# A change to a kernel

A Trainium2 kernel in raw Bass. Each change is traced through the code before it is run; then its result is given, and at the end why.

## The inputs

From the reference program:

~~~python
D_MODEL = 1024
BATCH = 1
SEQ = 512
DEPTH = 1
ATTN_WIDTH = D_MODEL // 2
ATTN_HEAD_DIM = 64
ATTN_QK_DIM = ATTN_HEAD_DIM // 2
ATTN_HEADS = ATTN_WIDTH // ATTN_HEAD_DIM
POOL_WIDTH = D_MODEL // 4
POOL_WINDOWS = (2, 4, 8, 16)
POOL_GROUPS = len(POOL_WINDOWS)
POOL_GROUP_DIM = POOL_WIDTH // POOL_GROUPS
CONV_WIDTH = D_MODEL // 4
CONV_GROUPS = 4
CONV_K = 3
MIX_WIDTH = ATTN_WIDTH + POOL_WIDTH + CONV_WIDTH
IN_WIDTH = 3 * ATTN_WIDTH + POOL_WIDTH + 3 * CONV_WIDTH
D_FF = ((8 * D_MODEL // 3 + 255) // 256) * 256
Q_BLOCK = 128
EPS = 1e-6
N_MEM = 256
BLOCK = 128
FOX_HEADS = 8
FOX_HD = 64
SWA_HEADS = 8
SWA_KV_HEADS = 2
SWA_HD = 64
WINDOW = 128
MEM_HEADS = 4
MEM_HD = 128
N_BRANCH = 3
PEER_HEADS = 8
N_KEYS = 128
N_EXPERTS = N_KEYS * N_KEYS
PEER_QD = 256
PEER_TOPK = 16
PEER_CHUNK = 128
NEG_INF = -1e30
FOX_W = FOX_HEADS * FOX_HD
SWA_W = SWA_HEADS * SWA_HD
SWA_KV_W = SWA_KV_HEADS * SWA_HD
MEM_W = MEM_HEADS * MEM_HD
_drawn_inputs = setup_inputs
def setup_inputs(seed=0):
    out = dict(first_inputs(seed))
    for name, value in second_inputs(seed + 1).items():
        if name != "x":
            out[name + "_2"] = value
    return out
def setup_inputs(seed=0):
    import zlib
    import numpy as np
    out = dict(_drawn_inputs(seed))
    spreads = {}
    factors = {'lambda_q1': 8.0,
     'lambda_k1': 8.0,
     'lambda_q2': 5.238,
     'lambda_k2': 8.0,
     'norm1_g_2': 5.862,
     'b_gate_2': 8.0,
     'fox_q_g_2': 8.0,
     'fox_k_g_2': 8.0,
     'swa_q_g_2': 8.0,
     'swa_k_g_2': 8.0,
     'swa_sinks_2': 37.2,
     'mem_norm_g_2': 8.0,
     'mem_q_g_2': 8.0,
     'mem_k_g_2': 8.0,
     'norm2_g_2': 40.035}
    for name, (base, spread) in spreads.items():
        noise = np.random.default_rng([zlib.crc32(name.encode()), seed]).standard_normal(out[name].shape)
        drawn = base * np.exp(spread * noise) if base else spread * noise
        out[name] = jnp.asarray(drawn.astype(out[name].dtype))
    for name, factor in factors.items():
        out[name] = (out[name] * factor).astype(out[name].dtype)
    return out
~~~

## The kernel

This version passes the check below. Parts that the changes do not touch are left out, as marked.

~~~python
from contextlib import ExitStack
import concourse.bass as bass
from concourse import mybir
P = 128
T = 512
QT = T // P
D = 1024
KD = D // P
DFF = 2816
FT = DFF // P
# ... lines 11 to 17 stand in the diff
MEM_HEADS = 4
KEYS = 128
TOPK = 16
CANDS = TOPK + 7 * 8 + 8
EPS = 1e-6
NEG_INF = -1e30
LAMBDA_INIT = 0.2
SLAB = 2048
PARTS = 4
PART = SLAB // PARTS
N_ADA = 6 * D // 256
ADA_FIRST = 8
# ... lines 30 to 35 stand in the diff
GT = 64
TD = T - P
GB = TD // GT
HOTS = 8
U_PICKS = 10
U_BLOCKS = ((8, 0), (8, 0), (8, 0), (8, 0), (8, 0), (4, 2))
assert HEADS + U_PICKS + sum(a + b for a, b in U_BLOCKS) == PAIRS and len(U_BLOCKS) == GB and GB % 2 == 0
U_AT = HEADS + U_PICKS
HOT_AT = N_MID + U_AT
SLOTS = 128
DOTS, DOT_TOKENS = 2, 5
assert SLOTS * DOT_TOKENS == (TD - GT) * DOTS
U_GOT, V_GOT = 6, 8
STORES = 8
V_GATHERS = SLOTS // PAIRS
V_AHEAD = 3
F32 = mybir.dt.float32
F32R = mybir.dt.float32r
U32 = mybir.dt.uint32
I32 = mybir.dt.int32
ALU = mybir.AluOpType
ACT = mybir.ActivationFunctionType
AX = mybir.AxisListType.X
COLS = [("b_ada", 48), ("g_mix", 8), ("g_subln", 4), ("pool_scale", 2), ("conv", 6), ("g_ffn", 8),
        ("g_final", 8), ("g_norm1", 8), ("b_gate", 24), ("g_fox_q", 1), ("g_fox_k", 1), ("g_swa_q", 1),
        ("g_swa_k", 1), ("g_mem", 8), ("g_mem_q", 1), ("g_mem_k", 1), ("g_norm2", 8), ("b_forget", 1),
        ("sinks", 8), ("lambda", 128), ("w_forget", 64), ("w_pool", 128)]
COL_AT = {}
N_COLS = 0
for _name, _width in COLS:
    COL_AT[_name] = (N_COLS, N_COLS + _width)
    N_COLS += _width
TABLES = [("ident", 128), ("mean_all", 128), ("mean_64", 128), ("mean_128", 128), ("distance", 896),
          ("pool_recip", 1024), ("causal", 128), ("swa_distance", 256), ("swa_mask", 256), ("iota", 128),
          ("iota16", 16)]
TABLE_AT = {}
N_TABLE = 0
for _name, _width in TABLES:
# ... lines 74 to 83 left out
def build(nc, x_in, stream, cols_in, tables_in, mem_in, keys_in, u_rows, v_rows, out):
    g_dram = nc.dram_tensor("gates_dram", [GB, P, KEYS, GT], F32, kind="Internal").ap()
    gelu_dram = nc.dram_tensor("gelu_dram", [PAIRS, P, 2, TD], F32, kind="Internal").ap()
    with ExitStack() as ctx:
# ... lines 88 to 125 left out
        bank = [two_banks[i // 2][:, 512 * (i % 2):512 * (i % 2) + 512] for i in range(8)]
# ... lines 127 to 140 left out
        S = [at(512 * i, 512) for i in range(8)]
# ... lines 142 to 193 left out
        v_first = (N_ADA + N_MID + PAIRS) % 2
# ... lines 195 to 230 left out
        values_used = sem("values_used")
# ... lines 232 to 249 left out
            "first": (X, T, lambda k: gs[:, 0, k:k + 1], lambda k: mod[:, k:k + 1], "A"),
            "ffn": (X, T, lambda k: gs[:, 1, k:k + 1], lambda k: mod[:, 24 + k:25 + k], "A"),
            "final": (X, T, lambda k: c_("g_final", k), None, None),
            "second": (X, T, lambda k: c_("g_norm1", k), None, "A"),
            "mem": (mem_t, MEM, lambda k: c_("g_mem", k), None, "B"),
            "peer": (X, T, lambda k: c_("g_norm2", k), None, "A"),
        }
        HEAD_NORMS = {
            "subln": ([Ot[:, i, :] for i in range(4)], T, mean_64, lambda i: small[:, 8 + i:9 + i]),
            "fox_q": ([Qt[:, i, :] for i in range(4)], T, mean_64, lambda i: small[:, 16:17]),
            "fox_k": ([Kt[:, i, :] for i in range(4)], T, mean_64, lambda i: c_("g_fox_k")),
            "swa_q": ([Qt[:, i, :] for i in range(4)], T, mean_64, lambda i: small[:, 17:18]),
            "swa_k": ([Kt[:, 0, :]], T, mean_64, lambda i: c_("g_swa_k")),
            "mem_q": ([Qt[:, i, :] for i in range(4)], T, mean_128, lambda i: small[:, 18:19]),
            "mem_k": ([mem_kt[:, i, :] for i in range(4)], MEM, mean_128, lambda i: c_("g_mem_k")),
        }
        def att(kind):
            if kind == "diff":
                return dict(heads=HEADS, parts=2, k0=lambda q: 0, k1=lambda q: QT,
                            q=lambda h, p: (Qt[64 * (h % 2) + 32 * p:64 * (h % 2) + 32 * p + 32, h // 2, :]),
                            k=lambda h, p: (Kt[64 * (h % 2) + 32 * p:64 * (h % 2) + 32 * p + 32, h // 2, :]),
                            v=lambda h, j: V[:, j, HD * h:HD * h + HD], m=HD,
                            o=lambda h: (64 * (h % 2), h // 2, Ot))
            if kind == "fox":
                return dict(heads=HEADS, parts=1, k0=lambda q: 0, k1=lambda q: q + 1,
                            q=lambda h, p: Qt[64 * (h % 2):64 * (h % 2) + 64, h // 2, :],
                            k=lambda h, p: Kt[64 * (h % 2):64 * (h % 2) + 64, h // 2, :],
                            v=lambda h, j: V[:, j, HD * h:HD * h + HD], m=HD,
                            o=lambda h: (64 * (h % 2), h // 2, Ot))
            if kind == "swa":
                return dict(heads=HEADS, parts=1, k0=lambda q: max(q - 1, 0), k1=lambda q: q + 1,
                            q=lambda h, p: Qt[64 * (h // 4):64 * (h // 4) + 64, h % 4, :],
                            k=lambda h, p: Kt[64 * (h // 4):64 * (h // 4) + 64, 0, :],
                            v=lambda h, j: V[:, j, HD * (h // 4):HD * (h // 4) + HD], m=HD,
                            o=lambda h: (64 * (h // 4), h % 4, Ot))
            return dict(heads=MEM_HEADS, parts=1, k0=lambda q: 0, k1=lambda q: MEM // P,
                        q=lambda h, p: Qt[:, h, :], k=lambda h, p: mem_kt[:, h, :],
                        v=lambda h, j: mem_v[:, j, P * h:P * h + P], m=P, o=lambda h: (0, h, mem_o))
# ... lines 288 to 294 stand in the diff
        def p_place(kind, u, p, turn0):
            if kind == "diff":
                return at(17316 + 512 * (u % 2), 512) if p else S[2 + u % 2]
            return bank[6 + (turn0 + u) % 2][:, :]
        L_SLOTS = {_kind: [S[0], S[1]] for _kind in BRANCHES}
        L_SLOTS["diff"] = [S[0], S[1], at(12288, 512), at(12800, 512)]
        recip_counts = at(512 * 6, 1024)
        ada_places = [at(4096 + SLAB * i, SLAB) for i in range(4)] + \
            [t[:, 4 * i:4 * i + 4, :].rearrange("p a b -> p (a b)") for t in (B_plain, B_lo_plain) for i in range(2)] + \
            [at(12288 + SLAB * i, SLAB) for i in range(2)]
        c_psum = two_banks[3][:, :]
        def ada_turn(s):
            return ADA_PLACE[:s].count(ADA_PLACE[s])
        def whole_bank(name, k):
            return bank[(2 if name == "first" else 6) + k % 2]
        tile_signal = []
        def head_root(b, i):
            return bank[(6, 7, 5 - b, 4 + b)[i]]
        @block.sync
        def _(sp):
            base = N_ADA + N_MID + PAIRS
            sp.dma_start(c_row, cols_in[:, N_COLS:N_COLS + D]).then_inc(c_loaded, 16)
            def load_slab(w):
                sp.dma_start(raw[:, w % 2, :], stream[N_ADA + w, :, :]).then_inc(slab_loaded[w % 2], 16)
            def load_ada(s):
                place = ADA_PLACE[s]
                sp.dma_start(ada_places[place], stream[s, :, :]).then_inc(ada_loaded[place], 16)
            for s in range(ADA_FIRST):
                if s == ADA_FIRST - 2:
                    load_slab(0)
                load_ada(s)
# ... lines 326 to 333 stand in the diff
                    if s in (21, 22):
                        sp.wait_ge(diff_ready, 1)
                    else:
                        before = max(n for n in range(s) if ADA_PLACE[n] == ADA_PLACE[s])
# ... lines 338 to 344 stand in the diff
            for w in range(base - N_ADA - tail, base - N_ADA):
                sp.wait_ge(slab_split, w - 1)
                load_slab(w)
            def value_slab(s, j):
                slot = (base + j) % 2
                sp.wait_ge(slab_split, s + (j + base - N_ADA - 1))
                sp.dma_start(raw[:, slot, :], stream[s + (base + j), :, :]).then_inc(slab_loaded[slot], 16)
            def gelus_of(s, d):
                for j in range(2):
                    sp.wait_ge(gelu_stored[j], s * 8 + (16 * d + 16))
                sp.dma_start(gelu_in[:, d, :].rearrange("p (s x) -> p s x", s=2),
                             gelu_dram[s + 2 * d:s + 2 * d + 2, :, :, :].rearrange("s p i t -> p s (i t)"))\
                    .then_inc(pair_loaded[d], 16)
            def gates_of(s, d):
                sp.dma_start(g_in[:, d, :].rearrange("p (q x) -> p q x", q=GB),
                             g_dram[:, :, 2 * s + 4 * d:2 * s + 4 * d + 4, :].rearrange("q p e t -> p q (e t)"))\
                    .then_inc(pair_loaded[d], 16)
            for j in range(2):
                value_slab(0, j)
            sp.wait_ge(g_stored[0], 8 * STORES * GB)
            for d in range(2):
                gelus_of(0, d)
            sp.wait_ge(g_stored[1], 8 * STORES * GB)
            gates_of(0, 0)
            for s in range(2, PAIRS, 2):
                value_slab(s, 0)
                if s == 2:
                    gates_of(0, 1)
                if s + 2 < PAIRS:
                    n, d = (s + 2) // 4 * 4, (s + 2) // 2 % 2
                    if n:
                        sp.wait_ge(act_ready, n + 2 * d - 2)
                        gelus_of(n, d)
                        gates_of(n, d)
                value_slab(s, 1)
            for n, q in enumerate((QT - 1, *range(QT - 1))):
                sp.wait_ge(x_done, 2 * n + 2)
                sp.dma_start(out[P * q:P * q + P, :], y_tok[:, q, :]).then_inc(stored, 16)
            sp.wait_ge(stored, 16 * QT)
        @block.gpsimd
        def _(pool):
# ... lines 386 to 418 left out
            with pool.Fori(2, IN_PARTS - 1, 2) as s:
# ... lines 420 to 438 left out
            assert n_u == SLOTS
# ... lines 440 to 454 left out
            assert n_v == SLOTS
        @block.tensor
        def _(pe):
            take = Taken(pe).take
            at_ = {"slab": 0, "lin": 0, "work": 0, "turn": 0, "values": 0}
# ... lines 460 to 470 left out
            def lin_done(last, b):
                ready_in[b] += 1
                tile_signal.append((lin_ready[b], ready_in[b]))
                last.then_inc(lin_ready[b], 1)
            def slab_done(last):
                tile_signal.append((slab_used, at_["slab"]))
                last.then_inc(slab_used, 1)
# ... lines 478 to 489 left out
            def slab():
# ... lines 491 to 493 left out
                return (N_ADA + s) % 2
# ... lines 495 to 506 left out
            def features_on_partitions(which, n_slabs, kts=KD, n=T, beside=iter(())):
                for _ in range(n_slabs):
                    slot = slab()
                    for m in range(2):
# ... lines 511 to 513 left out
                        lin_done(last, b) if m == 0 else slab_done(last)
                        next(beside, None)
            def behind_split(which, ks=range(KD), waits=range(KD), n_slabs=1, stride=256, ahead=None):
# ... lines 517 to 519 left out
                for k in ks:
# ... lines 521 to 524 left out
                    for i, b in enumerate(banks):
# ... lines 526 to 530 left out
                        if k == ks[-1]:
                            if i % per_slab < per_slab - 1:
                                lin_done(last, b)
                            else:
                                tile_signal.append((slab_used, at_["slab"] - n_slabs + 1 + i // per_slab))
                                last.then_inc(slab_used, 1)
            def tokens_on_partitions(which, n_slabs, blocks, first=0, width=256, beside=iter(())):
                for _ in range(n_slabs):
                    if width == 256:
                        slot = slab()
                    else:
                        slot = (N_ADA + at_["slab"] - 1) % 2
                    for q in range(blocks):
# ... lines 544 to 546 left out
                        lin_done(last, b) if q < blocks - 1 else slab_done(last)
# ... lines 548 to 554 left out
                        for q in range(blocks):
                            last = mm(bank[4 + b][:, P * q:P * q + P], S[3 if last_tile else 4][:, P * q:P * q + P], mean_all,
                                      start=not last_tile and q == 0, stop=last_tile == 1, skip_group_check=True)
                    last.then_inc(work_ready[b], 1)
                    return b, blocks
                for k in range(KD):
                    take(norm_square)
                    for q in range(blocks):
                        last = mm(bank[4 + b][:, P * q:P * q + P], S[k % 4][:, P * q:P * q + P], mean_all,
                                  start=k == 0 and q == 0, stop=k == KD - 1, skip_group_check=True)
                    if k < 4:
                        last.then_inc(square_summed, 1)
                last.then_inc(work_ready[b], 1)
                return b, blocks
            def norm_spread(b, blocks):
                take(root_inverted)
                for q in range(blocks):
                    last = mm(bank[4 + b][:, P * q:P * q + P], roots[:, q:q + 1].to_broadcast([P, P]), ident,
                              start=q == 0, stop=True, skip_group_check=True)
                last.then_inc(root_spread, 1)
            def norm(name):
                norm_spread(*norm_sums(name))
            def keep_clock(n, to):
                for _ in range(n):
                    mm(to, mean_all, tab[:, :], start=True, stop=True, skip_group_check=True)
            def head_norm(*names):
                def mean_of(g, mean, n):
                    take(square_ready)
                    b = work()
                    mm(bank[4 + b][:, 0:n], mean, S[g % 2][:, 0:n], start=True, stop=True).then_inc(work_ready[b], 1)
                g = 0
                for name in names:
                    tiles, n, mean, _ = HEAD_NORMS[name]
                    for _ in tiles:
                        yield mean_of(g, mean, n)
                        g += 1
            out_part = {}
            def attention(kind):
# ... lines 593 to 600 stand in the diff
                        b = work()
                        mm(bank[4 + b][:, :], ident[0:HEADS, h:h + 1].to_broadcast([HEADS, P]), c_heads,
                           start=True, stop=True, skip_group_check=True).then_inc(work_ready[b], 1)
                    for p in range(a["parts"]):
                        b = work()
                        w = P * (a["k1"](q) - a["k0"](q))
                        if kind == "diff":
                            rows = slice(64 * (h % 2) + 32 * p, 64 * (h % 2) + 32 * p + 32)
                            queries, keys_ = act_tile("B", h // 2, P * q, P), (keys_split[:, 0, h // 2, :], keys_split[:, 1, h // 2, :])
                            product(bank[4 + b][:, :], [([x[rows, :] for x in queries], [x[rows, :] for x in keys_])])\
                                .then_inc(work_ready[b], 1)
                            continue
                        last = mm(bank[4 + b][:, 0:w], a["q"](h, p)[:, P * q:P * q + P],
                                  a["k"](h, p)[:, P * a["k0"](q):P * a["k1"](q)], start=True, stop=kind != "fox",
                                  skip_group_check=True)
                        if kind == "fox":
                            last = mm(bank[4 + b][:, w - P:w], ident, causal, start=False, stop=True,
                                      skip_group_check=True)
                        last.then_inc(work_ready[b], 1)
                def turns(u):
                    h, q = us[u]
                    take(p_ready)
                    b = turn()
                    for j in range(a["k1"](q) - a["k0"](q)):
                        last = pe.transpose(bank[6 + b][:, P * j:P * j + P], S[4 + u % 2][:, P * j:P * j + P], ident)
                    last.then_inc(turn_ready[b], 1)
                def values(u):
                    h, q = us[u]
# ... lines 629 to 634 stand in the diff
                        last = mm(bank[o_bank[h]][row:row + a["m"], P * q:P * q + P], a["v"](h, j),
# ... lines 636 to 645 stand in the diff
                        if k == 0:
                            gate["bank"] = lin()
                            if m % 2 == 0:
                                gate["slot"] = slab()
                        to = bank[gate["bank"]][:, :]
                        (lh, ll), (rh, rl) = w_tile(gate["slot"], 256 * k + P * (m % 2)), act_tile("A", k)
                        mm(to, lh, rh, start=k == 0, stop=False, skip_group_check=True)
# ... lines 653 to 666 stand in the diff
                            out_part["slot"] = slab()
                    to, m = bank[out_part["bank"]][:, :], OUT_TILES[j]
                    (lh, ll), (rh, rl) = w_tile(out_part["slot"], 512 * (k - 4) + P * (m % 4)), act_tile("B", k)
                    mm(to, lh, rh, start=k == 4, stop=False, skip_group_check=True)
                    mm(to, lh, rl, start=False, stop=False, skip_group_check=True)
                    last = mm(to, ll, rh, start=False, stop=k == KD - 1, skip_group_check=True)
                    if k == KD - 1:
                        slab_done(last) if j == 3 else lin_done(last, out_part["bank"])
# ... lines 675 to 682 stand in the diff
                        values(u - 3)
            take(const_loaded, 16 * 3)
            norm("first")
            for _ in range(HEAD_BUSY):
                mm(bank[0][:, :], mean_all, tab[:, :], start=True, stop=True, skip_group_check=True)
            behind_split("A")
            stage()
            features_on_partitions("A", 3)
            features_on_partitions("A", 4)
            pe.wait_ge(diff_ready, 1)
            for g in range(2):
                b = work()
                for r in range(2):
                    last = mm(bank[4 + b][64 * r:64 * r + 64, :], c_("w_pool", 64 * g, 64)[64 * r:64 * r + 64, :],
                              S[g][64 * r:64 * r + 64, :], start=True, stop=True, skip_group_check=True)
                last.then_inc(work_ready[b], 1)
            tokens_on_partitions("A", 2, QT)
            stage()
            attention("diff")
            stage()
            b = work()
            for i in range(4):
                take(square_ready)
                for q in range(QT):
                    last = mm(head_root(b, i)[:, P * q:P * q + P], S[i][:, P * q:P * q + P], mean_64,
                              start=q == 0, stop=True, skip_group_check=True)
                last.then_inc(heads_summed if i < 3 else work_ready[b], 1)
            def spread_heads():
                for i in range(4):
                    for q in range(QT):
                        for r in range(2):
                            at_head = 8 * i + 2 * q + r
                            if q + r == 0:
                                take(root_inverted)
                            last = mm(head_root(b, i)[HD * r:HD * r + HD, P * q:P * q + P],
                                      roots[:, at_head:at_head + 1].to_broadcast([P, HD]), ident,
                                      start=q == 0, stop=True, skip_group_check=True)
                    last.then_inc(root_spread, 1)
# ... lines 721 to 734 left out
            for k in range(4):
                take(lo_ready)
                for m in range(4):
                    last = output_tile(m, out_banks[m], slot, (k,), m >= 2 and k == 0, k == 3)
                    if k == 3:
                        lin_done(last, out_banks[m]) if m < 3 else slab_done(last)
            stage()
            slot = slab()
            for m in range(4, KD):
                b = lin()
                last = output_tile(m, b, slot, range(4), True, True)
                lin_done(last, b) if m < KD - 1 else slab_done(last)
# ... lines 747 to 763 left out
            for br in BRANCHES:
                features_on_partitions("A", 1)
                if br == "fox":
                    b = lin()
                    lin_done(product(bank[b][0:HEADS, :], [((wf_hi[:, k, :], wf_lo[:, k, :]), act_tile("A", k))
# ... lines 769 to 773 left out
                elif br == "swa":
# ... lines 775 to 778 left out
                    lin_done(product(bank[b][:, :], [(w_tile(slot, 256 * k), act_tile("A", k))
# ... lines 780 to 796 left out
                for m in range(4):
# ... lines 798 to 800 left out
                    if m < 3:
                        lin_done(last, b)
                slab_done(last)
# ... lines 804 to 813 left out
            def u_half(s, odd, j, before=N_MID, token=None):
                slot = (N_ADA + before + odd + (s if isinstance(s, int) else 0)) % 2
# ... lines 816 to 864 left out
            for q, (with_tokens, between) in enumerate(U_BLOCKS):
                per_half = GT // (2 * with_tokens)
                every = KD // per_half
                with pe.Fori(0, with_tokens - 1, 2) as s:
# ... lines 869 to 913 left out
            with pe.Fori(0, PAIRS - 7, 4) as s:
# ... lines 915 to 919 left out
        def _(act):
            take = Taken(act).take
            at_ = {"tile": 0, "work": 0, "turn": 0, "values": 0, "probs": 0}
# ... lines 923 to 937 left out
            def tile(read, skip=0):
                n = at_["tile"]
                at_["tile"] += 1
                act.wait_ge(*tile_signal[n])
# ... lines 942 to 944 left out
            def skip(n):
                at_["tile"] += n
# ... lines 947 to 961 left out
            def after_residual():
                n0 = at_["tile"]
                skip(KD)
# ... lines 965 to 995 left out
                        root(tiles[i - 1][1], S[2 + (i - 1) % 2])
                    if i == len(tiles):
                        for _ in range(min(2, len(tiles))):
                            take(normed)
                    yield
            def attention(kind):
                a = att(kind)
                us = units(a)
                turn0, w0 = at_["turn"], at_["work"]
                p_before = at_["probs"]
                v0 = at_["values"]
                i = 0
                per_head = KD // a["heads"]
                for u in range(len(us) + 3):
                    if u < len(us):
                        h, q = us[u]
                        w = P * (a["k1"](q) - a["k0"](q))
                        for p in range(a["parts"]):
                            n = w0 + u * a["parts"] + p + (h + 1 if kind == "fox" else 0)
                            act.wait_ge(work_free[n % 2], n // 2 + 1)
                            if u >= 2:
                                act.wait_ge(p_ready, p_before + u - 1)
                                if kind != "diff":
                                    act.wait_ge(turn_free[(turn0 + u) % 2], (turn0 + u) // 2)
                            if kind == "swa":
                                act.activation(small[:, 32 + i % 4:33 + i % 4], c_("sinks", h), ACT.Exp,
                                               bias=small[:, 24 + i % 2:25 + i % 2])
                            places = len(L_SLOTS[kind])
                            act.activation(p_place(kind, u, p, turn0)[:, 0:w], L_SLOTS[kind][i % places][:, 0:w],
                                           ACT.Exp, scale=-1.0, bias=small[:, 24 + i % places:25 + i % places],
                                           accum_out=small[:, 28 + i % 4:29 + i % 4]).then_inc(exp_ready, 1)
                            i += 1
                    if 1 <= u <= len(us):
                        h, q = us[u - 1]
                        w = P * (a["k1"](q) - a["k0"](q))
                        n = at_["turn"]
                        at_["turn"] += 1
                        act.wait_ge(turn_ready[n % 2], n // 2 + 1)
                        if u - 1 >= 2:
# ... lines 1035 to 1044 stand in the diff
                        tile(lambda b: act.activation(o[row:row + a["m"], i_o, :], b[row:row + a["m"], :], ACT.Copy))
                at_["values"] += len(us)
                at_["probs"] += len(us)
                at_["work"] += len(us) * a["parts"] + (HEADS if kind == "fox" else 0)
            act.dma_start(col[:, :], cols_in[:, 0:N_COLS]).then_inc(const_loaded, 16)
            act.dma_start(tab[:, :], tables_in[:, 0:512]).then_inc(const_loaded, 16)
            act.wait_ge(c_loaded, 16)
            act.activation(c_psum, c_row, ACT.Silu).then_inc(c_ready, 1)
            act.wait_ge(const_loaded, 16 * 3)
            take(small_ready)
            squares("first")
            norm("first")
            stage_end()
            act.activation(wf_hi[:, :, :], c_("w_forget", 0, 64).rearrange("p (k h) -> p k h", k=KD), ACT.Copy)\
                .then_inc(small_done, 1)
            act.activation(small[:, 4:6], small[:, 2:4], ACT.Exp).then_inc(small_done, 1)
            load(dist, "distance")
            load(recip_counts, "pool_recip")
            for i in range(2):
                copy_to(pool_in[:, i, 8:8 + T])
            for i in range(2):
                copy_to(c_gate_t[:, i, :])
            skip(2)
            for i in range(2):
                copy_to(b_gate_t[:, i, :])
            act.wait_ge(ada_used, 16)
            for i in range(4):
                n = at_["tile"]
                copy_to(Qt[:, i, :], scale=small[:, 12 + i:13 + i])
                act.wait_ge(lin_free[n % 4], n // 4 + 1)
                act.activation(B_hi[:, i, :], Qt[:, i, :], ACT.Copy).then_inc(hi_ready, 1)
            split(2, lambda i: S[4 + i], "B", first=6)
            act.wait_ge(ada_used, 17)
            for i in range(4):
                copy_to(Kt[:, i, :])
            at_["work"] += 2
            act.wait_ge(ada_used, 18)
            for c in range(2):
                for q in range(QT):
# ... lines 1084 to 1090 left out
            attention("diff")
# ... lines 1092 to 1109 left out
            for g in FFN_GROUPS:
                for i in range(g):
                    tile(lambda b: act.activation(S[i % 2], b[:, :], ACT.Silu))
                    take(whole_ready)
                    skip(1)
# ... lines 1115 to 1118 left out
                else:
                    skip(8)
# ... lines 1121 to 1127 left out
            for n_br, br in enumerate(BRANCHES):
# ... lines 1129 to 1142 left out
                if br == "fox":
                    skip(1)
# ... lines 1145 to 1190 left out
                skip(KD)
# ... lines 1192 to 1305 left out
        def _(dve):
# ... lines 1307 to 1316 left out
            def tile(read):
                n = at_["tile"]
                at_["tile"] += 1
                dve.wait_ge(*tile_signal[n])
                read(bank[n % 4]).then_inc(lin_free[n % 4], 1)
            def skip(n):
                at_["tile"] += n
# ... lines 1324 to 1384 left out
                    dve.scalar_tensor_tensor(out=t, in0=t, scalar=gain, in1=r[:, 0:n], op0=ALU.mult, op1=ALU.mult)\
                        .then_inc(normed, 1)
                at_["normed"] += len(tiles)
                dve.wait_ge(normed, at_["normed"])
            def attention(kind):
                a = att(kind)
                us = units(a)
                n0, e0 = at_["turn"], at_["exp"]
                i = 0
                def logits(u):
                    nonlocal i
                    h, q = us[u]
                    w = P * (a["k1"](q) - a["k0"](q))
                    if q == 0 and kind == "fox":
                        b, n = work()
                        dve.tensor_copy(ck[:, h % 2, :], bank[4 + b][:, :]).then_inc(work_free[b], 1)
                        dve.wait_ge(work_free[b], n)
                    if q == 0 and kind == "swa":
                        step(dve.scalar_tensor_tensor(out=swa_bias[:, h % 2, :], in0=swa_nd, scalar=2.0 ** -(h + 1),
                                                      in1=swa_mask, op0=ALU.mult, op1=ALU.add))
                    for p in range(a["parts"]):
                        places = len(L_SLOTS[kind])
                        L = L_SLOTS[kind][i % places][:, 0:w]
                        top = small[:, 24 + i % places:25 + i % places]
                        b, n = work()
                        s = bank[4 + b][:, 0:w]
                        if i >= places:
                            dve.wait_ge(exp_ready, e0 + i + 1 - places)
                        first, times = 3.0e38, -1.0
                        if kind == "diff":
                            bias, times = dist[:, 384 - P * q:384 - P * q + T], 2.0 ** -(h + 1)
                        elif kind == "fox":
                            bias, times = ck[:, h % 2, 0:w], 1.0
                        elif kind == "swa":
                            bias, first = swa_bias[:, h % 2, 256 - w:256], small[:, 48 + h:49 + h]
                        else:
                            bias = zero[:, :].to_broadcast([P, w])
                        dve.tensor_tensor_reduce(L, bias, s, times, first, ALU.add, ALU.min, top)\
# ... lines 1423 to 1429 stand in the diff
                    h, q = us[u]
                    w = P * (a["k1"](q) - a["k0"](q))
                    parts = a["parts"]
                    j = parts * u
                    dve.wait_ge(exp_ready, e0 + j + parts)
                    if u >= 2:
                        n = n0 + u - 2
                        dve.wait_ge(turn_ready[n % 2], n // 2 + 1)
                    sums = small[:, 28 + j % 4:28 + j % 4 + parts]
                    inv = small[:, 36 + 2 * (u % 2):36 + 2 * (u % 2) + parts]
                    if kind == "swa":
                        step(dve.tensor_tensor(sums, sums, small[:, 32 + j % 4:33 + j % 4], ALU.add))
                    step(dve.reciprocal(inv, sums))
                    p0 = p_place(kind, u, 0, n0)
                    if kind == "diff":
                        p1 = p_place(kind, u, 1, n0)
                        step(dve.tensor_scalar(p1, p1, inv[:, 1:2], small[:, 6:7], ALU.mult, ALU.mult))
                        dve.scalar_tensor_tensor(out=S[4 + u % 2], in0=p0, scalar=inv[:, 0:1], in1=p1,
                                                 op0=ALU.mult, op1=ALU.add).then_inc(p_ready, 1)
                    else:
                        dve.tensor_scalar(S[4 + u % 2][:, 0:w], p0[:, 0:w], inv, None, ALU.mult).then_inc(p_ready, 1)
                for u in range(len(us) + 1):
                    if u < len(us):
# ... lines 1453 to 1463 stand in the diff
            for h in range(HEADS):
                rows = slice(64 * (h % 2), 64 * (h % 2) + 64)
                dve.memset(small[rows, 12 + h // 2:13 + h // 2], -(2.0 ** (h + 1)) * 32 ** -0.5)
            def modulations(*slabs):
                for s in slabs:
                    place = ADA_PLACE[s]
                    dve.wait_ge(ada_loaded[place], 16 * (ada_turn(s) + 1))
                    for m in range(2):
                        w = ada_places[place][:, D * m:D * m + D]
                        ins = dve.scalar_tensor_tensor(out=w, in0=w, scalar=1.0, in1=c_psum, op0=ALU.mult, op1=ALU.mult,
                                                       accum_out=mod[:, 2 * s + m:2 * s + m + 1])
                    ins.then_inc(ada_used, 1)
            dve.wait_ge(c_ready, 1)
            modulations(0)
            take(const_loaded, 16 * 3)
            lam = c_("lambda", 0, 128)
            for i in range(2):
                step(dve.tensor_tensor(S[5][:, 32 * i:32 * i + 32], lam[:, 64 * i:64 * i + 32],
                                       lam[:, 64 * i + 32:64 * i + 64], ALU.mult))
            dve.tensor_reduce(small[:, 2:4], S[5][:, 0:64].rearrange("p (i n) -> p i n", i=2), AX, ALU.add)\
                .then_inc(small_ready, 1)
            dve.tensor_scalar(small[:, 8:12], c_("g_subln", 0, 4), 1.0 - LAMBDA_INIT, None, ALU.mult)
            dve.tensor_scalar(small[:, 16:17], c_("g_fox_q"), -(HD ** -0.5), None, ALU.mult)
            dve.tensor_scalar(small[:, 48:56], c_("sinks", 0, 8), -1.0, None, ALU.mult)
            dve.tensor_scalar(small[:, 17:18], c_("g_swa_q"), HD ** -0.5, None, ALU.mult)
            dve.tensor_scalar(small[:, 18:19], c_("g_mem_q"), P ** -0.5, None, ALU.mult)
            biases = bank[3][:, 0:56]
            dve.tensor_copy(biases, col[:, 0:56])
            dve.tensor_copy(ident_r[:, :], ident)
            def gain(i, g):
                a = 8 + 24 * i
                return dve.scalar_tensor_tensor(out=gs[:, i, :], in0=mod[:, a:a + 8], scalar=1.0, in1=c_(g, 0, 8),
                                                op0=ALU.add, op1=ALU.mult)
            modulations(*range(1, ADA_FIRST - 1))
            def first_modulation():
                modulations(ADA_FIRST - 1)
                step(dve.drain())
                n = 2 * ADA_FIRST
# ... lines 1502 to 1515 left out
            skip(2)
            n = at_["tile"]
            skip(2)
# ... lines 1519 to 1524 left out
            skip(2 + 4 + 4 + 8)
# ... lines 1526 to 1557 left out
            modulations(*range(ADA_MID, N_ADA))
# ... lines 1559 to 1570 left out
            attention("diff")
# ... lines 1572 to 1598 left out
            def residual(gate=None, norm=None):
                for m in range(KD):
                    if norm and m >= 2:
                        add_squares(norm, m - 1) if m < KD - 1 else None
                    if gate is None:
                        tile(lambda b: dve.tensor_tensor(X[:, m, :], b[:, :], X[:, m, :], ALU.add))
                    else:
                        tile(lambda b: dve.scalar_tensor_tensor(out=X[:, m, :], in0=b[:, :],
                                                                scalar=mod[:, gate + m:gate + m + 1],
# ... lines 1608 to 1614 left out
            for g in FFN_GROUPS:
                for i in range(g):
                    n = at_["tile"]
                    dve.wait_ge(lin_free[n % 4], n // 4 + 1)
                    skip(1)
# ... lines 1620 to 1630 left out
            for br in BRANCHES:
                skip(4)
                if br == "fox":
# ... lines 1634 to 1642 left out
                    skip(4 + 8)
                    stage_end()
                elif br == "swa":
                    skip(1 + QT)
                    head_norm("swa_q", "swa_k")
                else:
                    norm("mem")
                    stage_end()
                    skip(4 + 4)
# ... lines 1652 to 1679 left out
            def top16(sources, values, indices, rests):
                for s, v in zip(sources, values):
                    ins = dve.max(v[:, 0:8], s)
                step(ins)
                for s, v, i in zip(sources, values, indices):
                    dve.max_index(i[:, 0:8], v[:, 0:8], s)
                for s, v, r in zip(sources, values, rests):
                    ins = dve.match_replace(r, v[:, 0:8], s, -3.0e38)
                step(ins)
                for v, r in zip(values, rests):
                    ins = dve.max(v[:, 8:16], r)
                step(ins)
                for v, i, r in zip(values, indices, rests):
                    ins = dve.max_index(i[:, 8:16], v[:, 8:16], r)
            top_iu, sum_iu = top_i.bitcast(U32), sum_i.bitcast(U32)
            for h in range(HEADS):
                skip(2)
# ... lines 1697 to 1761 left out
            def one_hot(t, j):
                dve.wait_ge(hot_used, t + (j + 1))
                e1, e2, gate = (picks_t[:, i, bass.ds(t + j, 1)] for i in range(3))
                dve.tensor_scalar(hot[j][0], iota_psum, e1, None, ALU.is_equal)
                dve.tensor_scalar(hot[j][1], iota_psum, e2, gate, ALU.is_equal, ALU.mult)\
# ... lines 1767 to 1778 left out
            with dve.Fori(TD - GT, TD - HOTS + 1, HOTS) as t:
# ... lines 1780 to 1830 left out
def _stream(i):
    import numpy as np
    slabs = []
    def columns(w, first=0, last=None):
        for a in range(first, w.shape[1] if last is None else last, 256):
            slabs.append(_slab(w[:, a:a + 256]))
    ada = i["w_ada"][0].T.reshape(N_ADA, 2, P, D).transpose(0, 2, 1, 3).reshape(N_ADA, P, SLAB)
    slabs.extend(ada)
# ... lines 1839 to 1844 left out
    assert len(slabs) == N_ADA + IN_FIRST
    w = i["w_out"][0]
    for k, m in ((1, 1), (1, 0), (0, 0), (0, 1)):
        slabs.append(_slab(w[512 * k:512 * k + 512, 512 * m:512 * m + 512]))
    wg, wd = i["w_gate_up"][0], i["w_down"][0]
    f = 0
    for g in FFN_GROUPS:
        for j in range(f, f + g):
            slabs.append(_slab(np.concatenate([wg[:, P * j:P * j + P], wg[:, DFF + P * j:DFF + P * j + P]], 1)))
# ... lines 1854 to 1860 left out
    for n, br in enumerate(("fox", "swa", "mem")):
# ... lines 1862 to 1870 left out
        for m in range(2):
            slabs.append(_slab(w_o[n][:, 512 * m:512 * m + 512]))
# ... lines 1873 to 1876 left out
    for h in range(HEADS):
        slabs.append(_slab(i["w_peer_q_2"][0][:, 256 * h:256 * h + 256]))
        slabs.append(u[h])
    assert len(slabs) == N_ADA + N_MID + HEADS, len(slabs)
# ... lines 1881 to 1902 left out
def _tables():
# ... lines 1904 to 1912 left out
    for w in (2, 4, 8, 16):
        counts.append(np.clip(t + w - w // 2, 0, T) - np.clip(t - w // 2, 0, T))
# ... lines 1915 to 1938 left out
~~~

## The check

Each version is built for the chip and then run in the instruction-level simulator with its race detector on. The run must end, and the outputs must be finite and agree with the reference within bounds. A version can fail by a data race, a semaphore race, a deadlock, NaN or inf, wrong values, a read of memory that it has not written, or a refusal by the build. The simulator fills memory that was never written with NaN and refuses most reads of bytes that still belong to an earlier tile. The race detector takes semaphore waits and drains, with what follows from them, as order. Queue order serves between TensorE's matmuls and transposes, except in the row-tile case below; on another engine it does not order a compute instruction's write after an earlier compute instruction's read, whatever the distance. It also counts as data races, when nothing orders them, two engines on one PSUM bank and 32-partition quadrant, reads included; two matmuls from different row tiles of one tiling mode into one bank and quadrant; and two Pool instructions in which different Q7 cores both read or both write the same 16 partitions, the cores being counted from each operand's start partition. A wait on an engine's compute instruction covers its earlier compute instructions. Most reads of SBUF or PSUM bytes last written under another tensor's name are refused, padding included.

## Change 1, to the kernel above

~~~diff
--- before.py
+++ after.py
@@ -11,7 +11,6 @@
 FFN_GROUPS = (8, 8, 6)
 HEADS = 8
 HD = 64
-OUT_UNIT = 8
 STAGE_FILL = 3
 HEAD_BUSY = 4
 MEM = 256
@@ -30,6 +29,7 @@
 ADA_MID = 20
 ADA_PLACE = [*range(8), *range(8), 1, 2, 3, 7, 3, 8, 9, 3]
 IN_FIRST = 10
+LOADED_FIRST = 12
 N_MID = 93
 IN_PARTS = N_MID + N_MID % 2
 PAIRS = KEYS // 2
@@ -288,7 +288,7 @@
         def units(a):
             return [(h, q) for h in range(a["heads"]) for q in range(QT)]
         OUT_TILES = (4, 5, 6, 7, 2, 3)
-        assert OUT_UNIT + 4 * len(OUT_TILES) == HEADS * QT
+        OUT_UNITS = QT * len(OUT_TILES)
         BRANCHES = ("fox", "swa", "mem")
         NORM_ORDER = ("first", "ffn", "final", "second", "mem", "peer")
         ADDED = ("ffn", "final", "peer")
@@ -326,8 +326,8 @@
                 if s == 0:
                     sp.dma_start(X[:, :, :], x_in.rearrange("(k p) t -> p k t", p=P)).then_inc(const_loaded, 16)
             load_slab(1)
-            later = {2: range(8, 12), 3: range(12, 16), 4: (16, 17), 5: (18, 19), 6: (20,), 9: (21, 22, 23)}
-            for w in range(2, IN_FIRST):
+            later = {2: range(8, 12), 3: range(12, 16), 4: (16, 17), 5: (18, 19), 6: (20,), 10: (21, 22, 23)}
+            for w in range(2, LOADED_FIRST):
                 sp.wait_ge(slab_split, w - 1)
                 load_slab(w)
                 for s in later.get(w, ()):
@@ -338,7 +338,7 @@
                         sp.wait_ge(ada_used, before + 1)
                     load_ada(s)
             tail = (base - N_ADA) % 2
-            with sp.Fori(IN_FIRST, base - N_ADA - tail - 1, 2) as s:
+            with sp.Fori(LOADED_FIRST, base - N_ADA - tail - 1, 2) as s:
                 for j in range(2):
                     sp.wait_ge(slab_split, s + (j - 1))
                     sp.dma_start(raw[:, j, :], stream[s + (N_ADA + j), :, :]).then_inc(slab_loaded[j], 16)
@@ -593,8 +593,8 @@
                 a = att(kind)
                 us = units(a)
                 n0 = at_["turn"]
-                o_bank = {}
-                gate = {"signals": []}
+                o_bank, o_tile = {}, {}
+                gate = {}
                 def scores(u):
                     h, q = us[u]
                     if kind == "fox" and q == 0:
@@ -629,6 +629,7 @@
                     pe.wait_ge(turn_free[(n0 + u) % 2], (n0 + u) // 2 + 1)
                     if q == 0:
                         o_bank[h] = lin()
+                        o_tile[h] = len(tile_signal)
                     row = a["o"](h)[0]
                     for j in range(a["k0"](q), a["k1"](q)):
                         jj = j - a["k0"](q)
@@ -636,10 +637,10 @@
                                   S[6 + u % 2][:, P * jj:P * jj + P], start=jj == 0, stop=j == a["k1"](q) - 1)
                     last.then_inc(values_used, 1)
                     at_["values"] += 1
-                    if kind == "diff":
-                        if q == QT - 1:
-                            tile_signal.append((values_used, at_["values"]))
-                        return
+                    if q == QT - 1:
+                        tile_signal.insert(o_tile[h], (values_used, at_["values"]))
+                def gate_product(u):
+                    h, q = us[u]
                     per_head = KD // a["heads"]
                     for i in range(2 * per_head * q, 2 * per_head * (q + 1)):
                         m, k = per_head * h + i // KD, i % KD
@@ -653,14 +654,9 @@
                         mm(to, lh, rl, start=False, stop=False, skip_group_check=True)
                         last = mm(to, ll, rh, start=False, stop=k == KD - 1, skip_group_check=True)
                         if k == KD - 1:
-                            (slab_done(last) if m % 2 else lin_done(last, gate["bank"]))
-                            gate["signals"].append(tile_signal.pop())
-                    if q == QT - 1:
-                        tile_signal.append((values_used, at_["values"]))
-                        tile_signal.extend(gate["signals"])
-                        gate["signals"] = []
+                            slab_done(last) if m % 2 else lin_done(last, gate["bank"])
                 def output_product(u):
-                    j, k = (u - OUT_UNIT) // 4, 4 + u % 4
+                    j, k = u // QT, 4 + u % QT
                     if k == 4:
                         out_part["bank"] = lin()
                         if j % 4 == 0:
@@ -675,8 +671,10 @@
                 for u in range(len(us) + 3):
                     if u < len(us):
                         scores(u)
-                    if kind == "diff" and OUT_UNIT <= u < len(us):
+                    if kind == "diff" and u < OUT_UNITS:
                         output_product(u)
+                    if kind != "diff" and u < len(us):
+                        gate_product(u)
                     if 2 <= u <= len(us) + 1:
                         turns(u - 2)
                     if u >= 3:
@@ -1035,10 +1033,10 @@
                             act.wait_ge(values_used, v0 + u - 2)
                         act.activation(S[6 + (u - 1) % 2][:, 0:w], bank[6 + n % 2][:, 0:w], ACT.Copy)\
                             .then_inc(turn_free[n % 2], 1)
-                    if kind == "diff" and u > OUT_UNIT and u % 4 == 0 and u <= len(us):
+                    if kind == "diff" and 0 < u <= OUT_UNITS and u % QT == 0:
                         skip(1)
-                    if kind != "diff" and u >= 3 and us[u - 3][1] == QT - 1:
-                        for m in range(per_head * us[u - 3][0], per_head * (us[u - 3][0] + 1)):
+                    if kind != "diff" and 1 <= u <= len(us) and us[u - 1][1] == QT - 1:
+                        for m in range(per_head * us[u - 1][0], per_head * (us[u - 1][0] + 1)):
                             tile(lambda b: act.activation(gate_t[m], b[:, :], ACT.Copy))
                     if 2 <= u <= len(us) + 1 and us[u - 2][1] == QT - 1:
                         row, i_o, o = a["o"](us[u - 2][0])
@@ -1423,7 +1421,7 @@
                             .then_inc(work_free[b], 1)
                         i += 1
                 def add_output(m):
-                    skip(2 if m == OUT_TILES[0] else 1)
+                    skip(0 if m == OUT_TILES[0] else 1)
                     tile(lambda b: dve.scalar_tensor_tensor(out=X[:, m, :], in0=b[:, :], scalar=mod[:, 16 + m:17 + m],
                                                             in1=X[:, m, :], op0=ALU.mult, op1=ALU.add))
                 def normalise(u):
@@ -1453,11 +1451,11 @@
                         logits(u)
                     if u >= 1:
                         normalise(u - 1)
-                    if kind == "diff" and u > OUT_UNIT and u % 4 == 0:
-                        add_output(OUT_TILES[(u - OUT_UNIT) // 4 - 1])
+                    if kind == "diff" and 0 < u <= OUT_UNITS and u % QT == 0:
+                        add_output(OUT_TILES[u // QT - 1])
                 at_["turn"] += len(us)
                 at_["exp"] += len(us) * a["parts"]
-                skip(1 if kind == "diff" else a["heads"] + KD)
+                skip(a["heads"] + 1 - len(OUT_TILES) if kind == "diff" else a["heads"] + KD)
             step(dve.memset(small[:, :], 0.0))
             dve.memset(small[:, 0:1], EPS)
             dve.memset(small[:, 1:2], 1.0)
~~~

### Trace

1. The diff, in order.
 - `OUT_UNIT` goes; `LOADED_FIRST = 12` arrives; `OUT_UNITS = QT * len(OUT_TILES)` = 24.
 - SP: slabs 10 and 11 move out of the `Fori`. The ada loads 21 to 23 move from `w = 9` to `w = 10`. Touches `raw`, `slab_split`, `slab_loaded`, `ada_used`, `diff_ready`.
 - PE: `values` records `o_tile[h]` and inserts its signal there. The gate matmuls become `gate_product(u)`, issued after `scores(u)`. `output_product` runs at u = 0..23 instead of 8..31. Touches lin banks 0 to 3, `tile_signal`, slabs.
 - ACT: the skip for output tiles and the gate copies move to earlier iterations.
 - DVE: `add_output` runs at u = 4, 8, ..., 24, with new skips.

2. SP loads. Does parity or coverage break? The static loop covers w = 2..11 with `slab_split >= w - 1`, so w = 10 waits 9 and w = 11 waits 10. N_MID + PAIRS = 157 and tail = 1, so `Fori(12, 155, 2)` runs s = 12..154 and loads 12..155; the tail loads 156. At s = 12 the waits are 11 and 12, the same w - 1 rule. Start 12 is even, so slot j matches `w % 2`. No slab is missed or loaded twice.

3. Can SP now block itself? Loads 21 and 22 wait `diff_ready`, now after `slab_split >= 9`, meaning slab 8 split. The first part consumes 1 + 3 + 4 + 2 = 10 slabs, 0..9. PE reaches slabs 6 and 7 once ACT copies the `Qt` and `Kt` tiles, which wait `ada_used` 16 and 17; V waits 18. None needs ada 20 or later. DVE's `modulations(*range(ADA_MID, N_ADA))` waits for ada 21, and nothing printed makes slab 8's split depend on that. Ada 23 shares place 3 with ada 20, so it waits `ada_used >= 21`; ada 20 is loaded at w = 6 and used first. Slabs 10 and 11 follow without a printed cycle. The splitting loop itself is left out.

4. Places 8 and 9. Ada 21 lands in `at(12288, 2048)`, which diff later uses as L slots. The `diff_ready` wait is kept, and DVE executes the modulations that wait for this load before `attention("diff")`. Moving the load by one slab does not move it past that consumer.

5. Diff tile numbering on PE, from the first attention tile. u = 0: output 0 takes lin 0. u = 3: its signal is appended, then `values(0)` takes lin 1 with `o_tile[0]` = 1. u = 4: output 1 takes lin 2. u = 6: `values(3)` inserts at 1. u = 7: output 1's signal lands at 2, then head 1 takes lin 3 with `o_tile[1]` = 3. At u = 23, output 5 (lin 10) is signalled, then head 5 takes lin 11. It inserts at u = 26; head 6 at u = 27 sees length 12, head 7 gets 13. List and lin order agree: 14 tiles.

6. Diff consumers. ACT skips at u = 4, 8, ..., 24 and copies heads at 5, 9, ..., 33: indices 0, 1, 2, 3, ..., 12, 13. DVE takes 0 at u = 4, skips one and takes 2 at u = 8, and so to 10 at u = 24. The final skip is 8 + 1 - 6 = 3, so the total is 6 + 5 + 3 = 14. The numbering matches.

7. Fox and swa numbering, `per_head` = 1. Gate 0 takes lin 0 at u = 0 and signals at u = 3; head 0 takes lin 1; gate 1 takes lin 2 at u = 4. The pattern equals step 5, ending with gate 7 at 14 and head 7 at 15. ACT copies gate h at 4h + 4 and head h at 4h + 5; the last are u = 32 (allowed by `u <= len(us)`) and 33. DVE skips 8 + 8.

8. Mem, `per_head` = 2. Gate 0 is lin 0 (u = 0..1), gate 1 lin 1 (2..3), head 0 lin 2 at u = 3 with `o_tile` = 2. Gate 2 is lin 3 and is appended at u = 5; gate 3 is lin 4 at u = 6. `values(3)` in that iteration inserts at 2, before gate 2's signal. Head 1 sees length 5 at u = 7. ACT takes gates 0 and 1 at u = 4, head 0 at 5, gates 2 and 3 at 8. DVE skips 4 + 8.

9. Can four lin banks deadlock, taking a lin to need the tile four earlier freed? Mem is tightest. Gate 3 at PE u = 6 needs gate 0 freed, at ACT iteration 4, which needs `turns(3)` at PE u = 5. Gate 5 (lin 7, u = 10) needs gate 2 freed, at ACT iteration 8, which needs `turns(7)` at PE u = 9 and `values(5)` at u = 8. Gate 7 (lin 10, u = 14) needs ACT iteration 12, so PE u = 13. Each prerequisite is issued earlier. In diff, output 2 at u = 8 needs DVE iteration 4, whose inputs come from scores up to 4. There is no cycle.

10. Slabs and accumulation. Only gates take slabs inside those branches, still at even m; diff takes one at j = 0 and one at j = 4, so stream order is unchanged. `slab_done` at j = 3 (u = 15) precedes the `slab()` at u = 16. Each gate or output bank is held by one group while attention values use another lin bank. The Trainium skill's PSUM page says a starting matmul clears bits over the whole bank in its quadrants, which is harmless when groups have separate banks.

11. Does the output product read B tiles 4..7 too early? It now starts at u = 0. `stage()` directly precedes `attention("diff")` on PE, and scores(0) already reads B and `keys_split`. The producers of B 4, 5 and the low halves, and the body of `stage`, are left out; the printed place of `stage()` is the only evidence, and it favours safety. Gates read A, which the branch's projections have already read.

12. ACT writes `gate_t[m]` two iterations earlier. Its placement is left out, so an alias cannot be tested. `add_output` at u = 4 reads `mod`, written before attention; several waits on later DVE instructions lie between.

13. Forecast: the tile order, skip counts, slab order and bank waits all close. The riskiest new access is B 4..7 at u = 0, closed by `stage()` before `attention("diff")`, with some doubt because its body is unseen. Should that fail, a data race or a refused read of bytes last written under another tensor's name would come first. A pass is expected.

Verdict before the run: it passes the check (chance of passing: 77 in 100).

### Result

The version passed the check. It also gave the right result on a Trainium2 chip.

## Why change 1 passed

A near version failed with a data race:

~~~text
PsumBankConflict: PSUM bank conflict (core 0): Activation READ(banks2) and the earlier PE WRITE(banks2) both use PSUM bank 2, partitions 0-31, and nothing orders them: the earlier instruction is PE instruction #4970 and engine Activation is only synchronized with PE instructions through #4968.
Prior Instruction I-7886 :  PE Matmult out=[dt.float32@banks2_set+384:[[1024, 128], [1, 128]]] in=[dt.float32@arena_set+3712:[[18944, 128], [1, 128]], dt.float32@arena_set+10752:[[18944, 128], [1, 128]]] start_tensor_calc=False stop_tensor_calc=True tile_size=(128, 128) tile_position=(0, 0)  update:S[values_used]++1
[cut]
~~~

From that version to this one:

~~~diff
--- before.py
+++ after.py
@@ -594,5 +594,5 @@
                 us = units(a)
                 n0 = at_["turn"]
-                o_bank = {}
+                o_bank, o_tile = {}, {}
                 gate = {}
                 def scores(u):
@@ -630,4 +630,5 @@
                     if q == 0:
                         o_bank[h] = lin()
+                        o_tile[h] = len(tile_signal)
                     row = a["o"](h)[0]
                     for j in range(a["k0"](q), a["k1"](q)):
@@ -638,5 +639,5 @@
                     at_["values"] += 1
                     if q == QT - 1:
-                        tile_signal.append((values_used, at_["values"]))
+                        tile_signal.insert(o_tile[h], (values_used, at_["values"]))
                 def gate_product(u):
                     h, q = us[u]
~~~

Readers number tiles in the order `lin()` hands out banks: `dve.wait_ge(*tile_signal[n])` goes with `bank[n % 4]`, and ACT's `tile` waits on `tile_signal[n]` too. Gate or output groups run inside a head's four units, as they did before, so groups may finish in another order than they took banks; the change drops the `gate["signals"]` list that held gate signals back until the head's own.

Mem breaks first, with two gate groups per head. Head 0 takes its bank third (local index 2) at u = 3. Gate 2 takes the next at u = 4 and signals at u = 5, while `values(3)` ends head 0 only at u = 6. `o_tile[h] = len(tile_signal)` records 2, and `tile_signal.insert(o_tile[h], ...)` puts head 0 before gate 2.

The near version appends. Gate 2's signal then stands at index 2, so ACT's copy of head 0 waits for gate 2 and not for the last value matmul. The message fits: a `values_used` write at offset 384 (q = 3) of bank 2 over 128 partitions, which is mem's `m=P`, left unordered with an Activation read. Likely head 0; the message does not name it. ACT being synchronized through #4968 likely reflects its wait on `turns(4)`, issued just before the two value matmuls.

The deciding rule is the code's: signal n must belong to lin n.

The trace in hindsight. The forecast was right. Step 8 decided it: recounted, `values(3)` does insert at 2 ahead of gate 2's signal, and head 1 does see length 5. Steps 5 to 7 recount as well, with 14 tiles in diff and 16 each in fox and swa, and so do the prerequisites in step 9. Step 3 slips in one detail: by ACT's printed tile order the `Kt` tiles come from slabs 6 and 7 themselves, so PE reaches those slabs once the `Qt` copies free their banks; its conclusion stands. 

Step 13 ranked B 4..7 as the riskiest access; the near run shows that the insert guarded a real failure, which step 8 had already closed. Steps 3, 11 and 12 rested partly on left-out lines: the splitting loop, `stage` and the producers of B, and the placement of `gate_t`. The passing run settles those doubts for the simulator, and the chip run gave the right result.

To carry over. When a change interleaves groups that share rotating banks, compare the order in which banks are taken with the order in which completion signals are listed, for every kind of loop. Here only the kind with two gate groups per head finished out of order.
